# Two transformer layers with top-k sparse attention, retention and feed-forward

A Trainium2 kernel in raw Bass, and a series of changes to it. Each change is traced through the code, then its result is given.

The kernel runs `DEPTH` = 2 layers in a `Fori` loop on every engine, over 512 prompt tokens in four tiles and `NB` = 8 sample tokens in a fifth. SP streams weights through the `SLOTS` slots of `wring` and cache pages through `cring`. PE projects eight chunks tile by tile into banks `n % 2` of `ps` and issues transposes, attention and retention matmuls between the projection steps. ACT evacuates the banks and takes exponentials and roots, DVE does rotary embedding, top-k selection, gating and state updates, and Pool prepares queries and sums of squares. Counting semaphores order all of this, and SP clears the per-layer set before it lets the next layer start.

## The inputs

The reference program's inputs, by name, type and shape:

~~~text
x_prompt: float32 [1, 512, 1024]
x_sample: float32 [8, 1, 1024]
cache_k: float32 [2, 20, 128, 8, 64]
cache_v: float32 [2, 20, 128, 8, 64]
cache_kidx: float32 [2, 20, 128, 64]
state_ret: float32 [2, 8, 8, 64, 64]
page_table: int32 [8, 2]
w_in: float32 [2, 1024, 3908]
w_out: float32 [2, 1024, 1024]
g_ret: float32 [2, 512]
g_mix_pre: float32 [2, 1024]
g_mix_post: float32 [2, 1024]
g_ffn_pre: float32 [2, 1024]
g_ffn_post: float32 [2, 1024]
w_up: float32 [2, 1024, 4096]
w_down: float32 [2, 4096, 1024]
~~~

## The kernel

This version passes the check below. Parts that the changes do not touch are left out, as marked.

~~~python
import numpy as np
import concourse.bass as bass
from concourse import mybir
from contextlib import ExitStack
F32 = mybir.dt.float32
I32 = mybir.dt.int32
ALU = mybir.AluOpType
ACT = mybir.ActivationFunctionType
AX_X = mybir.AxisListType.X
D = 1024
DEPTH = 2
SEQ = 512
NB = 8
PAGE = 128
NPAGES = 2
PAST = PAGE * NPAGES
L = PAST + 1
HD = 64
NH = 8
NI = 4
FF = 4 * D
P = 128
KD = D // P
TOK = SEQ + NB
HALVES = (slice(0, SEQ // 2), slice(SEQ // 2, TOK))
WIDE = TOK - SEQ // 2
NT = SEQ // P
TILES = NT + 1
TOPK_P = min(256, SEQ // 4)
TOPK_S = min(256, L // 4)
W = 512
W_IDX = NI * HD + HD + NI
UNIT = 2048
SLOTS = 4
U_PROJ, U_OUT, U_UP = 16, 4, 8
UNITS = U_PROJ + U_OUT + 4 * U_UP
CHUNKS = 8
CONSTS = 14
FT = 16
ATT_FROM = 4 * TILES + 3
ATT_TILES = 7 * TILES - ATT_FROM
ATT_STEPS = NT * NH + 3
CSLOTS = 3
EPS = 1e-6
NEG = -1e30
MARK = -3e38
ATT_SCALE = HD ** -0.5
def rows(t):
    return P if t < NT else NB
def token_cols(t):
    return slice(t * P, t * P + rows(t))
def span(h):
    return HALVES[h].stop - HALVES[h].start
def tile_order(c):
    return [NT] + list(range(NT)) if c == CHUNKS - 1 else list(range(TILES))
def head_steps(c, i):
    slots = ATT_TILES * KD
    at = (c * TILES + i - ATT_FROM) * KD
    return [(k, (at + k) * ATT_STEPS // slots) for k in range(KD)
            if (at + k + 1) * ATT_STEPS // slots > (at + k) * ATT_STEPS // slots]
def product_items():
    both = [(m, h) for m in range(2 * FT) for h in range(2)]
    out = [("out", m, h, U_PROJ + m // 2) for h in range(2) for m in range(KD)]
    u = U_PROJ + U_OUT
    for half in range(2):
        first = [(m, h) for h in range(2) for m in range(4)] if half == 0 else both[0:8]
# ... lines 67 to 80 left out
ITEMS = product_items()
SQUARES = square_order()
# ... lines 83 to 89 left out
def counter():
    n = {}
    def up(sem):
        n[sem.num] = n.get(sem.num, 0) + 1
        return n[sem.num]
    return n, up
def build(nc, x, w_idx, w_all, gains, g_first, g_ret, cache_k, cache_v, cache_ki, state, pages, tab_cos, tab_sin,
          dmask, k_decay, q_decay, c_decay, s_gamma, ident, expand, select, diag, causal, sum_parts,
          y, k_out, v_out, ki_out, ret_out, ks_out, vs_out, kis_out, rets_out):
    ctx = ExitStack()
    with ctx:
        def sb(name, shape, dt=F32):
            return ctx.enter_context(nc.sbuf_tensor(name, shape, dt))
        x_feat = sb("x_feat", [P, KD, TOK])
# ... lines 104 to 109 left out
        at = [0]
        def part(size, **kw):
            at[0] += size
            return big[:, at[0] - size:at[0]].rearrange("p (t n) -> p t n", **kw)
# ... lines 114 to 163 left out
        op = sb("op", [P, HD]); op2 = caches[0:NB, 2048:3072].rearrange("p (h j e) -> p h j e", h=NH, j=2); o_s = s_sb[1][0:NB]
        gcol = sb("gcol", [P, 4, KD]); gfirst = sb("gfirst", [P, KD]); gret = sb("gret", [P, W])
        cosT = sb("cosT", [P, TILES, HD]); sinT = sb("sinT", [P, TILES, HD])
        dm = sb("dm", [P, NH, P]); kdec = sb("kdec", [P, NH]); qdec = sb("qdec", [P, 4, P])
        cdec = sb("cdec", [P, 4]); gam = sb("gam", [P, 1])
        idn = sb("idn", [P, P]); exps = sb("exps", [NB, 2, P]); sel = sb("sel", [P, 2, NB])
        parts = sb("parts", [P, W]); addp = sb("addp", [P, NB]); dg = sb("dg", [P, NH]); ones = sb("ones", [P, P]); eps = sb("eps", [P, 1])
        pg = sb("pg", [1, NB * NPAGES], I32)
        ps = ctx.enter_context(nc.psum_tensor("ps", [P, 8, 512], F32))
        def sem(name):
            return ctx.enter_context(nc.semaphore(name))
        const_in = sem("const_in"); zeroed = sem("zeroed"); layer_go = sem("layer_go"); y_out = sem("y_out")
        x_in = [sem(f"x_in{i}") for i in range(KD // 2)]
        pages_in = sem("pages_in")
        first_sq = sem("first_sq")
        first_sum = sem("first_sum")
        first_h = sem("first_h")
        gains_in = sem("gains_in")
        kidx_in = sem("kidx_in")
        state_in = sem("state_in")
# ... lines 184 to 187 left out
        rstd_ready = sem("rstd_ready")
        tok_mm = sem("tok_mm")
        tok_std = sem("tok_std")
        rtok_ready = sem("rtok_ready")
        h_ready = sem("h_ready")
        proj_done = sem("proj_done")
        part_mm = sem("part_mm")
        part_read = sem("part_read")
        proj_read = sem("proj_read")
        rope_done = sem("rope_done")
        tr_mm = sem("tr_mm")
        tr_read = sem("tr_read")
        ts_mm = sem("ts_mm")
        ts_read = sem("ts_read")
# ... lines 202 to 286 left out
            read = {"out": wo_read, "up0": up_read, "up1": up_read, "down0": dn0_read, "down1": dn1_read}[kind]
            return read, items_of(kind).index(before[-1]) + 1 + (2 * FT if kind == "up1" else 0)
        @block.sync
        def _(sp):
            sp.dma_start(pg[:], pages).then_inc(pages_in, 16)
            for k in range(0, KD, 2):
                sp.dma_start(x_feat[:, k:k + 2, :], x[:, k:k + 2, :]).then_inc(x_in[k // 2], 16)
            sp.wait_ge(pages_in, 16)
            page = [sp.value_load(pg[0:1, i:i + 1], min_val=0, max_val=cache_k.shape[1] - 1)
                    for i in range(NB * NPAGES)]
            with sp.Fori(0, DEPTH) as l:
                def layer(a, pat):
                    return a[bass.ds(l, 1)].rearrange(pat)
                def unit(u):
                    if u >= SLOTS:
                        sm, v = unit_used(u - SLOTS)
                        sp.wait_ge(sm, v)
                    if u < 2:
                        src = w_idx[bass.ds(l, 1), u:u + 1].rearrange("a b p n -> (a b p) n")
                        sp.dma_start(wring[u % SLOTS][:, 0:4 * W_IDX], src).then_inc(w_slot[u % SLOTS], 16)
                    else:
                        src = w_all[bass.ds(l, 1), u - 2:u - 1].rearrange("a b p n -> (a b p) n")
                        sp.dma_start(wring[u % SLOTS][:], src).then_inc(w_slot[u % SLOTS], 16)
                def cache_tile(i):
                    if i >= CSLOTS:
                        sp.wait_ge(cache_used, i - CSLOTS + 1)
                    c, b = cring[i % CSLOTS], i % NB
                    for j in range(NPAGES):
# ... lines 315 to 318 left out
                        else:
                            src = cache_v[bass.ds(l, 1), bass.ds(pid, 1)].rearrange("a b k n -> (a b k) n")
                            dst = c[:, j * W:(j + 1) * W]
                        sp.dma_start(dst, src).then_inc(c_slot[i % CSLOTS], 16)
                for u in range(4):
                    unit(u)
                sp.dma_start(gcol[:], layer(gains, "a p k n -> (a p) k n")).then_inc(gains_in, 16)
                sp.dma_start(gret[:], g_ret[bass.ds(l, 1)].to_broadcast([P, W])).then_inc(gains_in, 16)
                for b in range(NB):
                    for j in range(NPAGES):
                        src = cache_ki[bass.ds(l, 1), bass.ds(page[b * NPAGES + j], 1)].rearrange("a b d k -> (a b d) k")
                        sp.dma_start(kit[:, b, j * PAGE:(j + 1) * PAGE], src).then_inc(kidx_in, 16)
                for u in range(4, 8):
                    unit(u)
# ... lines 333 to 340 left out
                for i in range(NB + CSLOTS, 2 * NB):
                    cache_tile(i)
                sp.wait_ge(cache_used, 2 * NB)
                sp.dma_start(st, layer(state, "a p n -> (a p) n")).then_inc(state_in, 16)
                for u in range(12, UNITS):
                    unit(u)
                sp.drain().then_inc(ended, 1)
                sp.wait_ge(ended, 5)
                sp.sem_clear(cleared)
                sp.sem_inc(layer_go, 1)
            sp.dma_start(y, x_feat[:]).then_inc(y_out, 16)
            sp.wait_ge(y_out, 16)
        @block.tensor
        def _(pe):
            mm = nc.tensor.matmul
            pe.wait_ge(zeroed, 1)
            pe.wait_ge(const_in, 16 * CONSTS)
            pe.wait_ge(first_h, KD)
            counts, up = counter()
            def unit_here(u):
                pe.wait_ge(w_slot[u % SLOTS], 16 * (u // SLOTS + 1))
            def stats(norm, h):
                pe.wait_ge(sq_used, square_number(norm, h, KD - 1)[1])
                if counts.get(stat_mm.num, 0):
                    pe.wait_ge(std_ready, counts[stat_mm.num])
                mm(ps[:, 4, 0:span(h)], ones[:], ssum[:, HALVES[h]], start=True, stop=True).then_inc(stat_mm, 1)
                up(stat_mm)
            def add_parts(n):
                c = n // TILES
                pe.wait_ge(part_read, c + 1)
                width = W if c else W_IDX
                mm(ps[0:NB, n % 2, 0:width], addp[:], parts[:, 0:width], start=True, stop=True).then_inc(proj_done, 1)
            def project(c, between):
                width = W if c else W_IDX
                for i, t in enumerate(tile_order(c)):
                    n = c * TILES + i
                    if i == 0:
                        unit_here(2 * c)
                    if n >= 2:
                        pe.wait_ge(proj_read, n - 1)
                    ks = range(KD) if t < NT else (0, 2, 4, 6, 1, 3, 5, 7)
                    for j, k in enumerate(ks):
                        if i == 0 and j == (4 if t < NT else 2):
                            unit_here(2 * c + 1)
                        wt = wring[(2 * c + k // 4) % SLOTS][:, (k % 4) * width:(k % 4 + 1) * width]
                        if t < NT:
                            last = mm(ps[:, n % 2, 0:width], h_feat[:, k, token_cols(t)], wt,
                                      start=(k == 0), stop=(k == KD - 1))
                        else:
                            q4 = 32 * (k // 2)
                            last = mm(ps[q4:q4 + 32, n % 2, 0:width], h_feat[:, k, TOK - 32:TOK], wt,
                                      start=(k % 2 == 0), stop=(k % 2 == 1))
                        if j == 1 and n and (i == 0 or tile_order(c)[i - 1] == NT):
                            add_parts(n - 1)
                        if j < KD - 1:
                            between(i, j)
                    last.then_inc(proj_done if t < NT else part_mm, 1)
                    between(i, KD - 1)
            def transpose_group(z, c0, c1):
                g = counts.get(tr_mm.num, 0)
                if g >= 2:
                    pe.wait_ge(tr_read, g - 1)
                for t in range(NT):
                    last = nc.tensor.transpose(ps[0:c1 - c0, 4 + g % 2, t * P:(t + 1) * P], z[:, t, c0:c1], idn[:])
                last.then_inc(tr_mm, 1)
                up(tr_mm)
# ... lines 407 to 418 left out
            def beside_q(i, k):
# ... lines 420 to 424 left out
                if 1 <= i <= 3 and k % 2:
# ... lines 426 to 431 left out
                    mm(ps[:, 4 + j % 2, 0:(b + 1) * P], qiT[:, h // 2, b * P:(b + 1) * P], kiz[h % 2][:, 0:b + 1, :],
                       start=True, stop=True).then_inc(dot_mm, 1)
                if (i, k) == (3, KD - 1):
                    pe.wait_ge(kidx_in, 16 * NB * NPAGES)
# ... lines 436 to 479 left out
            def attend(i):
# ... lines 481 to 490 left out
                if i < NT * NH:
# ... lines 492 to 498 left out
                    mm(ps[:, 4 + i % 2, 0:(b + 1) * P], qz[b % 2][:, h, :], kT[:, h // 2, 0:(b + 1) * P],
                       start=True, stop=True).then_inc(att_mm, 1)
                if i >= 3:
                    j = i - 3
# ... lines 503 to 513 left out
                    last.then_inc(pv_mm, 1)
            def beside_heads(c, i, k):
                for slot, step in head_steps(c, i):
                    if slot == k:
                        attend(step)
            def beside_qb(i, k):
# ... lines 520 to 537 left out
                    g, q4, m = b // 4, 32 * (b % 4), NB + b
                    pe.wait_ge(c_slot[m % CSLOTS], 16 * NPAGES * (m // CSLOTS + 1))
                    for j in range(NPAGES):
                        last = mm(ps[q4:q4 + 32, 2 + g, 0:W], pts[:, 2 * g + j, q4:q4 + 32],
                                  cring[m % CSLOTS][:, j * W:(j + 1) * W], start=(j == 0), stop=(j == 1))
                    last.then_inc(cache_used, 1)
                if i >= 3:
                    beside_heads(4, i, k)
            def beside_kb(i, k):
                beside_heads(5, i, k)
                if (i, k) == (0, KD - 1):
                    pe.wait_ge(om_ready, 2)
                    for h in range(4):
                        for g in range(2):
                            last = mm(ps[:, 7, h * NB:(h + 1) * NB], vrep[:, g, h * P:(h + 1) * P], sel[:, g, :],
                                      start=(g == 0), stop=(g == 1))
                    last.then_inc(as_mm, 1)
            def chunk_scores(c):
                pe.wait_ge(qz_ready, NT + c + 1)
                for g in range(2):
                    if c:
                        pe.wait_ge(attm_ready, 2 * (c - 1) + g + 1)
                    for h in range(4 * g, 4 * g + 4):
                        last = mm(ps[:, 4 + g, (h % 4) * P:(h % 4 + 1) * P], kT[:, h // 2, c * P:(c + 1) * P],
                                  qz[c % 2][:, h, :], start=True, stop=True)
                    last.then_inc(ra_mm, 1)
# ... lines 564 to 592 left out
                    pe.wait_ge(bt_read, t)
                r = rows(t)
                for h in range(4):
                    last = nc.tensor.transpose(ps[:, 3, h * r:(h + 1) * r], zr[1][0:r, t, h * P:(h + 1) * P], idn[0:r, 0:r])
                last.then_inc(bt_mm, 1)
            def beside_vb(i, k):
                if i == 0:
                    if k == 0:
                        pe.wait_ge(rope_done, 5 * TILES)
                        pe.wait_ge(att_read, NT * NH)
                    transpose_group(zr[1] if k < 4 else zr[0], *pairs[k % 4])
                if (i, k) == (1, 3):
                    pe.wait_ge(tr_read, 19)
                    chunk_scores(0)
                if i >= 2:
                    if k == 1:
                        chunk_state(i - 2)
                    if k == 4:
                        chunk_output(i - 2)
                    if k == 5 and i >= 3:
                        chunk_turn(i - 3)
                    if k == 7:
                        chunk_scores(i - 1)
            def item(n):
# ... lines 617 to 624 left out
                for k in range(nk):
                    if kind == "up0" and m == 0:
                        pe.wait_ge(h_ready, KD * h + k + 1)
                    if nk == FT and m == 0 and h == 0:
                        half = int(kind[-1])
                        pe.wait_ge(f_ready, 2 * FT * half + 1 + max(items_of(f"up{half}").index(ITEMS.index(it)) for it in ITEMS
                                                                   if it[0] == f"up{half}" and it[1] == k))
                    last = mm(ps[:, item_bank(n), 0:span(h)], wring[u % SLOTS][:, (off + k) * P:(off + k + 1) * P],
# ... lines 633 to 672 left out
                stats(4, 1)
                next_layer(pe, l)
        @block.scalar
        def _(act):
            loads = [(gfirst[:], g_first), (idn[:], ident), (cosT[:], tab_cos), (sinT[:], tab_sin), (exps[:], expand),
                     (bias[:, 0:P], causal), (sel[:], select), (dg[:], diag), (dm[:], dmask), (kdec[:], k_decay),
                     (qdec[:], q_decay), (cdec[:], c_decay), (gam[:], s_gamma), (addp[:], sum_parts)]
            assert len(loads) == CONSTS
            for dst, src in loads:
                act.dma_start(dst, src).then_inc(const_in, 16)
            act.wait_ge(zeroed, 1)
            counts, up = counter()
            first = [ssum, pt_sbw[1][:, 0:TOK], p_sbw[1]]
            for k in range(KD):
                act.wait_ge(x_in[k // 2], 16)
                if k >= 3:
                    act.wait_ge(first_sum, k - 2)
                nc.scalar.activation(first[0 if k == 0 else 1 + k % 2][:], x_feat[:, k, :], ACT.Square).then_inc(first_sq, 1)
            act.wait_ge(const_in, 16 * CONSTS)
            for k in range(KD):
                nc.scalar.activation(h_feat[:, k, :], x_feat[:, k, :], ACT.Copy, scale=gfirst[:, k:k + 1]).then_inc(first_h, 1)
            act.wait_ge(first_h, KD)
            def square(norm, h, k, src):
# ... lines 696 to 706 left out
            def deviation(h):
                n = counts.get(std_ready.num, 0)
                act.wait_ge(stat_mm, n + 1)
                if n:
                    act.wait_ge(rstd_ready, n)
                nc.scalar.activation(std[:, HALVES[h]], ps[:, 4, 0:span(h)], ACT.Sqrt, bias=eps[:]).then_inc(std_ready, 1)
                act.wait_ge(std_ready, up(std_ready))
            def normed(norm, h, k, n):
                act.wait_ge(x_ready, n)
                nc.scalar.activation(h_feat[:, k, HALVES[h]], x_feat[:, k, HALVES[h]], ACT.Copy,
                                     scale=gcol[:, 1 if norm == 3 else 3, k:k + 1]).then_inc(h_ready, 1)
                square(norm, h, k, x_feat[:, k, HALVES[h]])
            def take_parts(c):
                n, width = c * TILES + tile_order(c).index(NT), W if c else W_IDX
                act.wait_ge(part_mm, c + 1)
                nc.scalar.activation(parts[:, 0:width], ps[:, n % 2, 0:width], ACT.Copy).then_inc(part_read, 1)
                act.wait_ge(part_read, up(part_read))
            def evacuate(c, i):
                t = tile_order(c)[i]
                n, r = c * TILES + i, rows(t)
                if t == NT and counts.get(part_read.num, 0) == c:
                    take_parts(c)
                act.wait_ge(proj_done, n + 1)
                src = ps[0:r, n % 2, 0:W if c else W_IDX]
                if c in (3, 7):
                    dst, sc = v_tok[0:r, t, :], 0
                elif c == 6:
                    dst, sc = gate[0:r, t, :], 0
                else:
                    m = {0: 0, 1: 1, 2: 2, 4: 3, 5: 4}[c] * TILES + t
                    if m >= 3:
                        act.wait_ge(rope_done, m - 2)
                    dst, sc = raw[m % 3][0:r, 0:(W if c else W_IDX - NI)], (1 if c == 5 else 0)
                    if c == 0:
                        nc.scalar.activation(wi[0:r, t, :], src[:, W_IDX - NI:W_IDX], ACT.Copy,
                                             scale=rtok[0:r, 2, t:t + 1]).then_inc(act_step, 1)
                        act.wait_ge(act_step, up(act_step))
                        src = src[:, 0:W_IDX - NI]
                nc.scalar.activation(dst, src, ACT.Copy, scale=rtok[0:r, sc, t:t + 1]).then_inc(proj_read, 1)
                act.wait_ge(proj_read, up(proj_read))
                if c == 6:
                    if t >= 3:
                        act.wait_ge(gate_ready, t - 2)
                    elif t == 0:
                        act.wait_ge(rope_done, 5 * TILES)
                    nc.scalar.activation(raw[t % 3][0:r], gate[0:r, t, :], ACT.Exp, scale=-1.0).then_inc(gate_exp, 1)
                    act.wait_ge(gate_exp, up(gate_exp))
            def take_groups(dsts):
                for d in dsts:
                    act.wait_ge(tr_mm, counts.get(tr_read.num, 0) + 1)
                    src = ps[:, 4 + counts.get(tr_read.num, 0) % 2, :]
                    if d is kiz:
                        keys = src[0:HD].rearrange("p (b n) -> p b n", n=P)
                        nc.scalar.activation(kiz[0][0:HD], keys, ACT.Copy).then_inc(act_step, 1)
                        act.wait_ge(act_step, up(act_step))
                        nc.scalar.activation(kiz[1][HD:P], keys, ACT.Copy).then_inc(tr_read, 1)
                        act.wait_ge(tr_read, up(tr_read))
                    else:
                        nc.scalar.activation(d, src, ACT.Copy).then_inc(tr_read, 1)
                        act.wait_ge(tr_read, up(tr_read))
            def attend(i):
                if i >= 11 and (i - 11) % NH == 0:
                    block_out((i - 11) // NH)
                if 2 <= i < NT * NH + 2:
# ... lines 771 to 774 left out
                    n = (j // NH + 1) * P
                    nc.scalar.activation(pt_sb[j % 2][:, 0:n], ps[:, 2 + j % 2, 0:n], ACT.Copy).then_inc(pt_ready, 1)
                    act.wait_ge(pt_ready, up(pt_ready))
                if i < NT * NH:
# ... lines 779 to 784 left out
            def block_out(b):
                act.wait_ge(pv_mm, NH * (b + 1))
                nc.scalar.activation(mix[:, 0:4, b * P:(b + 1) * P], ps[:, 6 + b % 2, :].rearrange("p (h n) -> p h n", h=4),
                                     ACT.Copy).then_inc(blk_read, 1)
                act.wait_ge(blk_read, up(blk_read))
            def gn_root(t):
                act.wait_ge(gvar_ready, t + 1)
                r = rows(t)
                nc.scalar.activation(gn_var[0:r, t, :], gn_var[0:r, t, :], ACT.Sqrt, bias=eps[0:r], scale=1.0 / HD).then_inc(gstd_ready, 1)
                act.wait_ge(gstd_ready, up(gstd_ready))
            def turned(t):
# ... lines 796 to 805 left out
            with act.Fori(0, DEPTH) as l:
# ... lines 807 to 820 left out
                act.dma_start(ki_out[bass.ds(l, 1)].rearrange("a (t p) n -> p (a t) n", p=P), zr[0][:, 0:NT, NI * HD:(NI + 1) * HD]).then_inc(out_ki, 16)
                act.dma_start(kis_out[bass.ds(l, 1)].rearrange("a p n -> (a p) n"), zr[0][0:NB, NT, NI * HD:(NI + 1) * HD]).then_inc(out_ki, 16)
                for j in range(3 * NI):
                    b = 1 + j // NI
# ... lines 825 to 835 left out
                act.wait_ge(wm_mm, 1)
                nc.scalar.activation(wm[:], ps[:, 6, 64:64 + 2 * NB].rearrange("p (g b) -> p g b", g=2), ACT.Copy).then_inc(wm_ready, 1)
                act.wait_ge(wm_ready, up(wm_ready))
                evacuate(2, 0)
# ... lines 840 to 842 left out
                q_s = ps[:, 7, 0:4 * NB].rearrange("p (h b) -> p b h", b=NB)
                nc.scalar.activation(qs[0:HD, :, 0:103:34], q_s[0:HD], ACT.Copy).then_inc(act_step, 1)
                act.wait_ge(act_step, up(act_step))
                nc.scalar.activation(qs[HD:P, :, 1:104:34], q_s[HD:P], ACT.Copy).then_inc(ts_read, 1)
                act.wait_ge(ts_read, up(ts_read))
                for i in range(2, TILES):
# ... lines 849 to 852 left out
                act.wait_ge(ts_mm, 3)
                nc.scalar.activation(kTs[:], ps[:, 7, 0:4 * NB].rearrange("p (h b) -> p h b", b=NB), ACT.Copy).then_inc(ts_read, 1)
                act.wait_ge(ts_read, up(ts_read))
                act.dma_start(k_out[bass.ds(l, 1)].rearrange("a (t p) n -> p (a t) n", p=P), zr[0][:, 0:NT, :]).then_inc(out_k, 16)
                act.dma_start(ks_out[bass.ds(l, 1)].rearrange("a p n -> (a p) n"), zr[0][0:NB, NT, :]).then_inc(out_k, 16)
                evacuate(3, 2)
                evacuate(3, 3)
# ... lines 860 to 868 left out
                for g in range(2):
                    nc.scalar.activation(vrep[:, g, :], ps[:, 6 + g, :], ACT.Copy).then_inc(vrep_ready, 1)
                    act.wait_ge(vrep_ready, up(vrep_ready))
                evacuate(4, 0)
                act.wait_ge(spt_mm, 1)
                nc.scalar.activation(pts[:], ps[:, 6, :].rearrange("p (i n) -> p i n", n=P), ACT.Copy).then_inc(spt_ready, 1)
                act.wait_ge(spt_ready, up(spt_ready))
                evacuate(4, 1)
                for n in range(ATT_FROM, 7 * TILES):
                    c, i = divmod(n, TILES)
                    for s, (slot, step) in enumerate(head_steps(c, i)):
                        attend(step)
                        if s == 0:
                            evacuate((n - 1) // TILES, (n - 1) % TILES)
                            if (c, i) == (5, 1):
                                act.wait_ge(as_mm, 1)
                                nc.scalar.activation(mix[:, 0:4, SEQ:TOK], ps[:, 7, 0:4 * NB].rearrange("p (h b) -> p h b", b=NB), ACT.Copy).then_inc(as_read, 1)
                                act.wait_ge(as_read, up(as_read))
                    if i == TILES - 1:
                        take_parts(c)
                evacuate(6, TILES - 1)
                block_out(NT - 1)
                take_groups([qT[:, h, :] for h in range(4)] + [kT[:, h, :] for h in range(4)])
                act.wait_ge(out_v, 32)
                evacuate(7, 0)
                zq = zr[1][0:NB, NT, :].rearrange("b (r d) -> b r d", d=32)
                zk = zr[0][0:NB, NT, :].rearrange("b (r d) -> b r d", d=32)
                vv = v_tok[0:NB, NT, :].rearrange("b (r d) -> b r d", d=HD)
                act.dma_start(qr[:], zq).then_inc(bounce, 16)
# ... lines 898 to 974 left out
        def _(dve):
# ... lines 976 to 999 left out
            def rope(c, i):
                j, nh = {0: 0, 1: 1, 2: 2, 4: 3, 5: 4}[c], (NH if c else NI + 1)
                z, t, r = zr[j % 2], i, rows(i)
                dve.wait_ge(proj_read, c * TILES + t + 1)
                a = raw[(j * TILES + t) % 3][0:r, 0:nh * HD].rearrange("p (h d) -> p h d", d=HD)
                zt = z[0:r, t, 0:nh * HD]
                t2 = rope_tmp[0:r, 0:nh * HD].rearrange("p (h d) -> p h d", d=HD)
                cs = cosT[0:r, t:t + 1, :].to_broadcast([r, nh, HD])
                sn = sinT[0:r, t:t + 1, :].to_broadcast([r, nh, HD])
                v.tensor_tensor(zt.rearrange("p (h d) -> p h d", d=HD), a, cs, ALU.mult).then_inc(dve_step, 1)
                dve.wait_ge(dve_step, up(dve_step))
                v.tensor_tensor(t2[:, :, 0:32], a[:, :, 32:64], sn[:, :, 0:32], ALU.mult).then_inc(dve_step, 1)
                dve.wait_ge(dve_step, up(dve_step))
                v.tensor_tensor(t2[:, :, 32:64], a[:, :, 0:32], sn[:, :, 32:64], ALU.mult).then_inc(dve_step, 1)
                dve.wait_ge(dve_step, up(dve_step))
                v.tensor_tensor(zt, zt, rope_tmp[0:r, 0:nh * HD], ALU.add).then_inc(rope_done, 1)
                dve.wait_ge(rope_done, up(rope_done))
# ... lines 1017 to 1029 left out
            def select_top(w, t8, rounds):
                for _ in range(rounds):
                    v.max(t8, w).then_inc(dve_step, 1)
                    dve.wait_ge(dve_step, up(dve_step))
                    v.match_replace(w, t8, w, MARK).then_inc(dve_step, 1)
                    dve.wait_ge(dve_step, up(dve_step))
            def block_mask(b):
                v.tensor_scalar(sc[b], sc[b], MARK, NEG, ALU.not_equal, ALU.mult).then_inc(bias_ready, 1)
                dve.wait_ge(bias_ready, up(bias_ready))
# ... lines 1039 to 1058 left out
            def sigmoid(t, part):
                r = rows(t)
                e = raw[t % 3][0:r]
                if part == 0:
                    dve.wait_ge(gate_exp, t + 1)
                    v.tensor_scalar(e, e, 1.0, None, ALU.add).then_inc(dve_step, 1)
                    dve.wait_ge(dve_step, up(dve_step))
                if part < 2:
                    lo = e[:, part * W // 2:(part + 1) * W // 2]
                    v.reciprocal(lo, lo).then_inc(dve_step, 1)
                    dve.wait_ge(dve_step, up(dve_step))
                if part == 2:
                    dve.wait_ge(gain_ready, t + 1)
                    v.tensor_tensor(gate[0:r, t, :], gate[0:r, t, :], e, ALU.mult).then_inc(gate_ready, 1)
                    dve.wait_ge(gate_ready, up(gate_ready))
            def decayed_keys(t):
                v.tensor_tensor(kbd[:, t, :].rearrange("p (h d) -> p h d", d=HD), zr[0][:, t, :].rearrange("p (h d) -> p h d", d=HD),
                                kdec[:].rearrange("p (h o) -> p h o", o=1).to_broadcast([P, NH, HD]), ALU.mult).then_inc(kbd_ready, 1)
                dve.wait_ge(kbd_ready, up(kbd_ready))
            stv = st[:].rearrange("p (d e) -> p d e", e=HD)
            def sample_state(q):
                d8 = slice(8 * q, 8 * q + 8)
                tv = rt[0][:].rearrange("p (d e) -> p d e", e=HD)
                if q == 0:
                    dve.wait_ge(bounce, 64)
                    dve.wait_ge(state_in, 16)
                v.tensor_tensor(tv, kr[:, d8].rearrange("p (d o) -> p d o", o=1).to_broadcast([P, 8, HD]),
                                vr[:].rearrange("p (o e) -> p o e", o=1).to_broadcast([P, 8, HD]), ALU.mult).then_inc(dve_step, 1)
                dve.wait_ge(dve_step, up(dve_step))
                sq = st[:, 512 * q:512 * (q + 1)]
                done = sret_ready if q == 3 else dve_step
                v.scalar_tensor_tensor(sq, sq, gam[:], rt[0][:], ALU.mult, ALU.add).then_inc(done, 1)
                dve.wait_ge(done, up(done))
                v.tensor_tensor(tv, stv[:, d8, :], qr[:, d8].rearrange("p (d o) -> p d o", o=1).to_broadcast([P, 8, HD]), ALU.mult).then_inc(dve_step, 1)
                dve.wait_ge(dve_step, up(dve_step))
                dst = op[:] if q == 0 else rt[1][:, 0:HD]
                v.tensor_reduce(dst, rt[0][:].rearrange("p (d e) -> p e d", e=HD), AX_X, ALU.add).then_inc(dve_step, 1)
                dve.wait_ge(dve_step, up(dve_step))
                if q:
                    done = sopart if q == 3 else dve_step
                    v.tensor_tensor(op[:], op[:], rt[1][:, 0:HD], ALU.add).then_inc(done, 1)
                    dve.wait_ge(done, up(done))
            def decay_scores(c):
                for g in range(2):
                    dve.wait_ge(ra_mm, 2 * c + g + 1)
                    if c and g == 0:
                        dve.wait_ge(o_mm, c)
                    v.tensor_tensor(attm[:, 4 * g:4 * g + 4, :], ps[:, 4 + g, :].rearrange("p (h n) -> p h n", h=4),
                                    dm[:, 4 * g:4 * g + 4, :], ALU.mult).then_inc(attm_ready, 1)
                    dve.wait_ge(attm_ready, up(attm_ready))
# ... lines 1109 to 1154 left out
            def update(g, h, k):
                hc = HALVES[h]
                v.scalar_tensor_tensor(upd[:, hc], osb[:, k, hc], gcol[:, g, k:k + 1], rstd_post[:, hc], ALU.mult, ALU.mult).then_inc(dve_step, 1)
                dve.wait_ge(dve_step, up(dve_step))
                v.tensor_tensor(x_feat[:, k, hc], x_feat[:, k, hc], upd[:, hc], ALU.add).then_inc(x_ready, 1)
                dve.wait_ge(x_ready, up(x_ready))
            def relu(n):
# ... lines 1162 to 1173 left out
            with dve.Fori(0, DEPTH) as l:
# ... lines 1175 to 1177 left out
                dve.wait_ge(dve_step, up(dve_step))
                v.tensor_scalar(rtok[:, 1, :], rtok[:, 0, :], HD ** -0.5, None, ALU.mult).then_inc(dve_step, 1)
                dve.wait_ge(dve_step, up(dve_step))
                v.tensor_scalar(rtok[:, 2, :], rtok[:, 0, :], NI ** -0.5 * HD ** -0.5, None, ALU.mult).then_inc(rtok_ready, 1)
                dve.wait_ge(rtok_ready, up(rtok_ready))
                for i in range(TILES):
# ... lines 1184 to 1204 left out
                v.tensor_copy(works[:], ps[0:NB, 6, P:P + L]).then_inc(ssc_read, 1)
                dve.wait_ge(ssc_read, up(ssc_read))
                select_top(works[:], tops[:], TOPK_S // 8)
                v.tensor_scalar(bias_s[:], works[:], MARK, NEG, ALU.not_equal, ALU.mult).then_inc(sbias_ready, 1)
                dve.wait_ge(sbias_ready, up(sbias_ready))
                rope(2, 2)
                select_top(sc[2], top8[:], 6)
                rope(2, 3)
                select_top(sc[2], top8[:], 6)
                rope(2, 4)
                select_top(sc[2], top8[:], TOPK_P // 8 - 12)
                block_mask(2)
                select_top(sc[3], top8[:], TOPK_P // 8)
                block_mask(3)
                for g in range(2):
                    dve.wait_ge(cache_used, 4 * g + 4)
                    v.reduce_max(mxs[:, g:g + 1], ps[:, 2 + g, 0:L], AX_X).then_inc(dve_step, 1)
                    dve.wait_ge(dve_step, up(dve_step))
                    v.tensor_scalar(nms[:, g:g + 1], mxs[:, g:g + 1], -ATT_SCALE, None, ALU.mult).then_inc(smx_ready, 1)
                    dve.wait_ge(smx_ready, up(smx_ready))
                for g in range(2):
                    dve.wait_ge(sp_exp, g + 1)
                    v.reciprocal(ris[:, g:g + 1], sms[:, g:g + 1]).then_inc(dve_step, 1)
                    dve.wait_ge(dve_step, up(dve_step))
                    v.tensor_scalar(ps_s[:, g, :], ps_s[:, g, :], ris[:, g:g + 1], None, ALU.mult).then_inc(sp_ready, 1)
                    dve.wait_ge(sp_ready, up(sp_ready))
                dve.wait_ge(tr_mm, 7)
                rope(4, 0)
                rope(4, 1)
                for g in range(2):
                    dve.wait_ge(cache_used, NB + 4 * g + 4)
                    dve.wait_ge(vrep_ready, g + 1)
                    v.scalar_tensor_tensor(vrep[:, g, :], vrep[:, g, :], ps_s[:, g, PAST:L], ps[:, 2 + g, :],
                                           ALU.mult, ALU.add).then_inc(dve_step, 1)
                    dve.wait_ge(dve_step, up(dve_step))
                    vg = vrep[:, g, :].rearrange("p (h d) -> p h d", d=HD)
                    v.tensor_tensor(vg, vg, dg[:].rearrange("p (h o) -> p h o", o=1).to_broadcast([P, NH, HD]), ALU.mult).then_inc(om_ready, 1)
                    dve.wait_ge(om_ready, up(om_ready))
                for n in range(ATT_FROM, 7 * TILES):
# ... lines 1244 to 1247 left out
                        dve.wait_ge(ts_mm, 3)
                    steps = head_steps(c, i)
                    for s, (slot, step) in enumerate(steps):
                        attend(step)
                        if s == 0 and n <= 6 * TILES:
                            rope((n - 1) // TILES, (n - 1) % TILES)
                        if n > 6 * TILES:
                            sigmoid(i - 1, min(s, 2))
                            if s == len(steps) - 1:
                                for part in range(len(steps), 3):
                                    sigmoid(i - 1, part)
                                decayed_keys(i - 1)
                sigmoid(TILES - 1, 0)
                sigmoid(TILES - 1, 1)
                sigmoid(TILES - 1, 2)
                decay_scores(0)
                sample_state(0)
                sample_state(1)
                for c in range(NT):
                    next_state(c)
                    centre(c)
                    if c < NT - 1:
# ... lines 1270 to 1311 left out
        def _(pool):
            pool.wait_ge(zeroed, 1)
            counts, up = counter()
            def queries(b):
                blk = slice((b % 4) * P, (b % 4 + 1) * P)
                q = qz[b % 2]
                nc.gpsimd.tensor_copy(q[0:HD, 0:NH:2, :], qT[0:HD, :, blk]).then_inc(pool_step, 1)
                pool.wait_ge(pool_step, up(pool_step))
                nc.gpsimd.tensor_copy(q[HD:P, 1:NH:2, :], qT[HD:P, :, blk]).then_inc(qz_ready, 1)
                pool.wait_ge(qz_ready, up(qz_ready))
            def centred_squares(t):
                r = rows(t)
                pool.wait_ge(o_read, t + 1)
                if t:
                    pool.wait_ge(gvar_ready, t)
                nc.gpsimd.tensor_tensor(osq[0:r], zr[1][0:r, t, :], zr[1][0:r, t, :], ALU.mult).then_inc(osq_ready, 1)
                pool.wait_ge(osq_ready, up(osq_ready))
            with pool.Fori(0, DEPTH) as l:
                counts.clear()
                pool.wait_ge(tr_read, 7)
                queries(0)
                queries(1)
                pool.wait_ge(ts_read, 3)
                for b in range(NB):
                    if b >= CSLOTS:
                        pool.wait_ge(cache_used, b - CSLOTS + 1)
                    kc = cring[b % CSLOTS][:].rearrange("p (h k) -> p h k", k=L)
                    nc.gpsimd.tensor_copy(kc[:, :, PAST], kTs[:, :, b]).then_inc(knew_done, 1)
                    pool.wait_ge(knew_done, up(knew_done))
                for b in range(2, NT):
                    pool.wait_ge(att_mm, NH * (b - 1))
                    queries(b)
                pool.wait_ge(gains_in, 32)
                for t in range(TILES):
                    r = rows(t)
                    pool.wait_ge(gate_exp, t + 1)
                    nc.gpsimd.tensor_tensor(gate[0:r, t, :], gate[0:r, t, :], gret[0:r, :], ALU.mult).then_inc(gain_ready, 1)
                    pool.wait_ge(gain_ready, up(gain_ready))
                pool.wait_ge(tr_read, 15)
                pool.wait_ge(att_mm, NH * NT)
                queries(NT)
                queries(NT + 1)
                for c in range(NT):
                    centred_squares(c)
                    if c < 2:
                        pool.wait_ge(ra_mm, 2 * (c + 1))
                        queries(NT + 2 + c)
                centred_squares(NT)
                for norm, h, k in SQUARES:
                    pool.wait_ge(sq_ready, square_number(norm, h, k)[0])
                    if k:
                        hc = HALVES[h]
                        added = square_number(norm, h, k)[1]
                        nc.gpsimd.tensor_tensor(ssum[:, hc], ssum[:, hc], sqr[added % 2][:, 0:span(h)], ALU.add).then_inc(sq_used, 1)
                        pool.wait_ge(sq_used, up(sq_used))
                next_layer(pool, l)
def constants():
# ... lines 1369 to 1383 left out
    for b in range(NB):
        expand[b, b // 4, 32 * (b % 4):32 * (b % 4) + 32] = 1.0
    diag = np.zeros((P, NH), f)
    for r in range(P):
        if r % 32 < NH:
            diag[r, r % 32] = 1.0
    sum_parts = np.zeros((P, NB), f)
    for q4 in range(32 - NB, P, 32):
        sum_parts[q4:q4 + NB] = np.eye(NB)
    return dict(
        sum_parts=sum_parts, tab_cos=np.concatenate([c, c], -1), tab_sin=np.concatenate([-s, s], -1), dmask=dmask.astype(f),
        k_decay=np.exp((P - 1.0 - i)[:, None] * lg[None, :]).astype(f), q_decay=qdec.astype(f),
        c_decay=np.exp(P * lg[pair]).astype(f),
        s_gamma=np.exp(lg[(np.arange(P) // 2) % NH]).astype(f)[:, None], ident=np.eye(P, dtype=f),
        expand=expand, select=np.ascontiguousarray(expand.transpose(2, 1, 0)), diag=diag,
        causal=np.where(i[None, :] <= i[:, None], 0.0, NEG).astype(f))
def kernel(x_prompt, x_sample, cache_k, cache_v, cache_kidx, state_ret, page_table, w_in, w_out, g_ret,
# ... lines 1401 to 1403 left out
    A = lambda a: np.asarray(a)
# ... lines 1405 to 1438 left out
    for name, a in arrays.items():
        a = np.ascontiguousarray(a)
        given[f"in_{name}"] = a
        args[name] = nc.dram_tensor(f"in_{name}", a.shape, mybir.dt.from_np(a.dtype), kind="ExternalInput").ap()
    for name, shape in outs.items():
        args[name] = nc.dram_tensor(f"o_{name}", shape, F32, kind="ExternalOutput").ap()
# ... lines 1445 to 1454 left out
~~~

## The check

Each version is built for the chip and then run in the instruction-level simulator with its race detector on. The run must end, and the outputs must be finite and agree with the reference within bounds. A version can fail by a data race (a PSUM bank conflict among them), a semaphore race, a deadlock, NaN or inf, wrong values, a read of memory that it has not written, or a refusal by the build. The simulator fills memory that was never written with NaN and refuses most reads of bytes that still belong to an earlier tile.

## Change 1, to the kernel above

~~~diff
--- before.py
+++ after.py
@@ -1228,6 +1228,8 @@
                     dve.wait_ge(dve_step, up(dve_step))
                     v.tensor_scalar(ps_s[:, g, :], ps_s[:, g, :], ris[:, g:g + 1], None, ALU.mult).then_inc(sp_ready, 1)
                     dve.wait_ge(sp_ready, up(sp_ready))
+                select_top(sc[3], top8[:], TOPK_P // 8 - 10)
+                block_mask(3)
                 dve.wait_ge(tr_mm, 7)
                 rope(4, 0)
                 rope(4, 1)
@@ -1251,12 +1253,12 @@
                         attend(step)
                         if s == 0 and n <= 6 * TILES:
                             rope((n - 1) // TILES, (n - 1) % TILES)
-                        if n > 6 * TILES:
-                            sigmoid(i - 1, min(s, 2))
-                            if s == len(steps) - 1:
-                                for part in range(len(steps), 3):
-                                    sigmoid(i - 1, part)
-                                decayed_keys(i - 1)
+                        if n > 6 * TILES and s < 3:
+                            sigmoid(i - 1, s)
+                    if n > 6 * TILES:
+                        for part in range(len(steps), 3):
+                            sigmoid(i - 1, part)
+                        decayed_keys(i - 1)
                 sigmoid(TILES - 1, 0)
                 sigmoid(TILES - 1, 1)
                 sigmoid(TILES - 1, 2)
~~~

The change adds `TOPK_P // 8 - 10` rounds of `select_top` on `sc[3]` and a `block_mask(3)` after the `sp_ready` loop, and moves the closing `sigmoid` parts and `decayed_keys` out of the step loop. Two things are to be checked: whether `sc[3]` holds the mask of exactly its top `TOPK_P` scores when attention reads it, and whether each `sigmoid` part runs exactly once per tile.

`TOPK_P // 8` is 16. Each `select_top` round takes eight maxima with `v.max(t8, w)` and writes `MARK` over them with `v.match_replace`, so the sixteen rounds printed earlier mark 128 entries per row of `sc[3]`. The first `block_mask(3)` computes `not_equal` to `MARK` times `NEG`: those 128 entries become 0 and all others -1e30. The added six rounds run on this mask and no longer on scores. Their maxima are the zeros, so 48 zeros become `MARK`. The second `block_mask(3)` returns 0 for those 48 and turns the other 80 zeros into -1e30.

The `attend(step)` calls from `ATT_FROM` on stand below this in the DVE program. The queries of the fourth prompt block therefore attend to 48 keys instead of 128.

`head_steps` gives 35 steps to 96 slots, which is three steps for each `n` from 31 to 34. `sigmoid(i - 1, s)` runs for `s` = 0, 1, 2, `range(3, 3)` is empty, and `decayed_keys` runs once. Each part runs once per tile, so the damage lies in the mask alone.

Verdict: it gives wrong values.

Result: the version gave wrong values.

~~~text
output 0 (1, 512, 1024): relative error 1.453e-01 (under 2e-2 is asked for); farthest at (0, 476, 747): -2.8929638862609863 for 0.45325738191604614
output 1 (8, 1, 1024): relative error 3.712e-06 (under 2e-2 is asked for); farthest at (7, 0, 277): -1.6203281879425049 for -1.620365858078003
output 2 (2, 1, 512, 8, 64): relative error 7.443e-02 (under 2e-2 is asked for); farthest at (1, 0, 494, 4, 44): -1.6583091020584106 for -0.6159830093383789
output 3 (2, 1, 512, 8, 64): relative error 7.477e-02 (under 2e-2 is asked for); farthest at (1, 0, 456, 1, 49): -0.31394627690315247 for -1.3152029514312744
output 4 (2, 1, 512, 64): relative error 7.478e-02 (under 2e-2 is asked for); farthest at (1, 0, 472, 11): 0.5447189807891846 for -0.399270623922348
[cut]
~~~

## Change 2, to the kernel above

This one passes the check and is taken as given; a later change starts from it.

~~~diff
--- before.py
+++ after.py
@@ -35,7 +35,7 @@
 U_PROJ, U_OUT, U_UP = 16, 4, 8
 UNITS = U_PROJ + U_OUT + 4 * U_UP
 CHUNKS = 8
-CONSTS = 14
+CONSTS = 13
 FT = 16
 ATT_FROM = 4 * TILES + 3
 ATT_TILES = 7 * TILES - ATT_FROM
@@ -94,7 +94,7 @@
         return n[sem.num]
     return n, up
 def build(nc, x, w_idx, w_all, gains, g_first, g_ret, cache_k, cache_v, cache_ki, state, pages, tab_cos, tab_sin,
-          dmask, k_decay, q_decay, c_decay, s_gamma, ident, expand, select, diag, causal, sum_parts,
+          dmask, k_decay, q_decay, c_decay, s_gamma, ident, expand, select, diag, causal,
           y, k_out, v_out, ki_out, ret_out, ks_out, vs_out, kis_out, rets_out):
     ctx = ExitStack()
     with ctx:
@@ -365,11 +365,6 @@
                     pe.wait_ge(std_ready, counts[stat_mm.num])
                 mm(ps[:, 4, 0:span(h)], ones[:], ssum[:, HALVES[h]], start=True, stop=True).then_inc(stat_mm, 1)
                 up(stat_mm)
-            def add_parts(n):
-                c = n // TILES
-                pe.wait_ge(part_read, c + 1)
-                width = W if c else W_IDX
-                mm(ps[0:NB, n % 2, 0:width], addp[:], parts[:, 0:width], start=True, stop=True).then_inc(proj_done, 1)
             def project(c, between):
                 width = W if c else W_IDX
                 for i, t in enumerate(tile_order(c)):
@@ -378,23 +373,15 @@
                         unit_here(2 * c)
                     if n >= 2:
                         pe.wait_ge(proj_read, n - 1)
-                    ks = range(KD) if t < NT else (0, 2, 4, 6, 1, 3, 5, 7)
-                    for j, k in enumerate(ks):
-                        if i == 0 and j == (4 if t < NT else 2):
+                    for k in range(KD):
+                        if i == 0 and k == 4:
                             unit_here(2 * c + 1)
                         wt = wring[(2 * c + k // 4) % SLOTS][:, (k % 4) * width:(k % 4 + 1) * width]
-                        if t < NT:
-                            last = mm(ps[:, n % 2, 0:width], h_feat[:, k, token_cols(t)], wt,
-                                      start=(k == 0), stop=(k == KD - 1))
-                        else:
-                            q4 = 32 * (k // 2)
-                            last = mm(ps[q4:q4 + 32, n % 2, 0:width], h_feat[:, k, TOK - 32:TOK], wt,
-                                      start=(k % 2 == 0), stop=(k % 2 == 1))
-                        if j == 1 and n and (i == 0 or tile_order(c)[i - 1] == NT):
-                            add_parts(n - 1)
-                        if j < KD - 1:
-                            between(i, j)
-                    last.then_inc(proj_done if t < NT else part_mm, 1)
+                        last = mm(ps[0:rows(t), n % 2, 0:width], h_feat[:, k, token_cols(t)], wt,
+                                  start=(k == 0), stop=(k == KD - 1))
+                        if k < KD - 1:
+                            between(i, k)
+                    last.then_inc(proj_done, 1)
                     between(i, KD - 1)
             def transpose_group(z, c0, c1):
                 g = counts.get(tr_mm.num, 0)
@@ -541,8 +528,7 @@
                         last = mm(ps[q4:q4 + 32, 2 + g, 0:W], pts[:, 2 * g + j, q4:q4 + 32],
                                   cring[m % CSLOTS][:, j * W:(j + 1) * W], start=(j == 0), stop=(j == 1))
                     last.then_inc(cache_used, 1)
-                if i >= 3:
-                    beside_heads(4, i, k)
+                beside_heads(4, i, k) if i >= 3 else None
             def beside_kb(i, k):
                 beside_heads(5, i, k)
                 if (i, k) == (0, KD - 1):
@@ -676,7 +662,7 @@
         def _(act):
             loads = [(gfirst[:], g_first), (idn[:], ident), (cosT[:], tab_cos), (sinT[:], tab_sin), (exps[:], expand),
                      (bias[:, 0:P], causal), (sel[:], select), (dg[:], diag), (dm[:], dmask), (kdec[:], k_decay),
-                     (qdec[:], q_decay), (cdec[:], c_decay), (gam[:], s_gamma), (addp[:], sum_parts)]
+                     (qdec[:], q_decay), (cdec[:], c_decay), (gam[:], s_gamma)]
             assert len(loads) == CONSTS
             for dst, src in loads:
                 act.dma_start(dst, src).then_inc(const_in, 16)
@@ -716,16 +702,9 @@
                 nc.scalar.activation(h_feat[:, k, HALVES[h]], x_feat[:, k, HALVES[h]], ACT.Copy,
                                      scale=gcol[:, 1 if norm == 3 else 3, k:k + 1]).then_inc(h_ready, 1)
                 square(norm, h, k, x_feat[:, k, HALVES[h]])
-            def take_parts(c):
-                n, width = c * TILES + tile_order(c).index(NT), W if c else W_IDX
-                act.wait_ge(part_mm, c + 1)
-                nc.scalar.activation(parts[:, 0:width], ps[:, n % 2, 0:width], ACT.Copy).then_inc(part_read, 1)
-                act.wait_ge(part_read, up(part_read))
             def evacuate(c, i):
                 t = tile_order(c)[i]
                 n, r = c * TILES + i, rows(t)
-                if t == NT and counts.get(part_read.num, 0) == c:
-                    take_parts(c)
                 act.wait_ge(proj_done, n + 1)
                 src = ps[0:r, n % 2, 0:W if c else W_IDX]
                 if c in (3, 7):
@@ -884,8 +863,6 @@
                                 act.wait_ge(as_mm, 1)
                                 nc.scalar.activation(mix[:, 0:4, SEQ:TOK], ps[:, 7, 0:4 * NB].rearrange("p (h b) -> p h b", b=NB), ACT.Copy).then_inc(as_read, 1)
                                 act.wait_ge(as_read, up(as_read))
-                    if i == TILES - 1:
-                        take_parts(c)
                 evacuate(6, TILES - 1)
                 block_out(NT - 1)
                 take_groups([qT[:, h, :] for h in range(4)] + [kT[:, h, :] for h in range(4)])
@@ -1387,11 +1364,8 @@
     for r in range(P):
         if r % 32 < NH:
             diag[r, r % 32] = 1.0
-    sum_parts = np.zeros((P, NB), f)
-    for q4 in range(32 - NB, P, 32):
-        sum_parts[q4:q4 + NB] = np.eye(NB)
     return dict(
-        sum_parts=sum_parts, tab_cos=np.concatenate([c, c], -1), tab_sin=np.concatenate([-s, s], -1), dmask=dmask.astype(f),
+        tab_cos=np.concatenate([c, c], -1), tab_sin=np.concatenate([-s, s], -1), dmask=dmask.astype(f),
         k_decay=np.exp((P - 1.0 - i)[:, None] * lg[None, :]).astype(f), q_decay=qdec.astype(f),
         c_decay=np.exp(P * lg[pair]).astype(f),
         s_gamma=np.exp(lg[(np.arange(P) // 2) % NH]).astype(f)[:, None], ident=np.eye(P, dtype=f),
~~~

## Change 3, on top of change 2

This one passes the check and is taken as given; a later change starts from it.

~~~diff
--- before.py
+++ after.py
@@ -167,7 +167,7 @@
         dm = sb("dm", [P, NH, P]); kdec = sb("kdec", [P, NH]); qdec = sb("qdec", [P, 4, P])
         cdec = sb("cdec", [P, 4]); gam = sb("gam", [P, 1])
         idn = sb("idn", [P, P]); exps = sb("exps", [NB, 2, P]); sel = sb("sel", [P, 2, NB])
-        parts = sb("parts", [P, W]); addp = sb("addp", [P, NB]); dg = sb("dg", [P, NH]); ones = sb("ones", [P, P]); eps = sb("eps", [P, 1])
+        dg = sb("dg", [P, NH]); ones = sb("ones", [P, P]); eps = sb("eps", [P, 1])
         pg = sb("pg", [1, NB * NPAGES], I32)
         ps = ctx.enter_context(nc.psum_tensor("ps", [P, 8, 512], F32))
         def sem(name):
@@ -191,8 +191,6 @@
         rtok_ready = sem("rtok_ready")
         h_ready = sem("h_ready")
         proj_done = sem("proj_done")
-        part_mm = sem("part_mm")
-        part_read = sem("part_read")
         proj_read = sem("proj_read")
         rope_done = sem("rope_done")
         tr_mm = sem("tr_mm")
~~~

## Change 4, to the kernel above

~~~diff
--- before.py
+++ after.py
@@ -596,12 +596,14 @@
                     last = nc.tensor.transpose(ps[:, 3, h * r:(h + 1) * r], zr[1][0:r, t, h * P:(h + 1) * P], idn[0:r, 0:r])
                 last.then_inc(bt_mm, 1)
             def beside_vb(i, k):
-                if i == 0:
-                    if k == 0:
+                if i == 0 and k % 2:
+                    if k == 1:
                         pe.wait_ge(rope_done, 5 * TILES)
                         pe.wait_ge(att_read, NT * NH)
-                    transpose_group(zr[1] if k < 4 else zr[0], *pairs[k % 4])
-                if (i, k) == (1, 3):
+                    transpose_group(zr[1], *pairs[k // 2])
+                if i == 1 and k < 4:
+                    transpose_group(zr[0], *pairs[k])
+                if (i, k) == (1, 5):
                     pe.wait_ge(tr_read, 19)
                     chunk_scores(0)
                 if i >= 2:
@@ -888,7 +890,9 @@
                         take_parts(c)
                 evacuate(6, TILES - 1)
                 block_out(NT - 1)
-                take_groups([qT[:, h, :] for h in range(4)] + [kT[:, h, :] for h in range(4)])
+                take_groups([qT[:, h, :] for h in range(4)])
+                take_parts(7)
+                take_groups([kT[:, h, :] for h in range(4)])
                 act.wait_ge(out_v, 32)
                 evacuate(7, 0)
                 zq = zr[1][0:NB, NT, :].rearrange("b (r d) -> b r d", d=32)
~~~

The change spreads the last chunk's transposes over two tiles, `zr[1]` in the first and `zr[0]` in the second, moves `chunk_scores(0)` to slot 5, and calls `take_parts(7)` between the `qT` and `kT` groups. Two things are to be checked: whether `part_read` and `tr_read` advance without a circular wait between the engines, and whether `chunk_scores(0)` reads completed `kT` and `qz`.

`tr_read` 19 is awaited once chunk 7's eight groups are issued, so eleven precede them. In the first tile PE runs `add_parts(34)` at `j == 1`, then groups 12 to 15 at slots 1, 3, 5 and 7; `part_mm` reaches 8 before slot 7. ACT's `evacuate(6, TILES - 1)` gets `proj_done` 35 from `add_parts(34)`, and the `qT` groups bring `tr_read` to 15. `take_parts(7)` needs `part_mm` 8, already given, and sets `part_read` 8. That increment follows `add_parts(34)` in PE's matmul order, so `parts` is free to be rewritten.

In the second tile slot 0 issues group 16, which needs `tr_read` 14. `add_parts(35)` finds `part_read` 8, and groups 17 to 19 follow. ACT takes all four into `kT`. `evacuate(7, 0)` finds the count at 8, not 7, skips `take_parts` and meets `proj_done` 36. No circle closes.

`chunk_scores(0)` at slot 5 follows all eight groups. `tr_read` 19 covers `kT`. Its wait for `qz_ready` 5 is met by `queries(NT)`, which Pool runs after `tr_read` 15, so `qz[0]` holds the new queries.

Verdict: it passes the check.

Result: the version passed the check.

## Change 5, on top of change 3

~~~diff
--- before.py
+++ after.py
@@ -173,7 +173,7 @@
         def sem(name):
             return ctx.enter_context(nc.semaphore(name))
         const_in = sem("const_in"); zeroed = sem("zeroed"); layer_go = sem("layer_go"); y_out = sem("y_out")
-        x_in = [sem(f"x_in{i}") for i in range(KD // 2)]
+        x_in = sem("x_in")
         pages_in = sem("pages_in")
         first_sq = sem("first_sq")
         first_sum = sem("first_sum")
@@ -288,7 +288,7 @@
         def _(sp):
             sp.dma_start(pg[:], pages).then_inc(pages_in, 16)
             for k in range(0, KD, 2):
-                sp.dma_start(x_feat[:, k:k + 2, :], x[:, k:k + 2, :]).then_inc(x_in[k // 2], 16)
+                sp.dma_start(x_feat[:, k:k + 2, :], x[:, k:k + 2, :]).then_inc(x_in, 16)
             sp.wait_ge(pages_in, 16)
             page = [sp.value_load(pg[0:1, i:i + 1], min_val=0, max_val=cache_k.shape[1] - 1)
                     for i in range(NB * NPAGES)]
@@ -668,7 +668,7 @@
             counts, up = counter()
             first = [ssum, pt_sbw[1][:, 0:TOK], p_sbw[1]]
             for k in range(KD):
-                act.wait_ge(x_in[k // 2], 16)
+                act.wait_ge(x_in, 16 * (k // 2 + 1))
                 if k >= 3:
                     act.wait_ge(first_sum, k - 2)
                 nc.scalar.activation(first[0 if k == 0 else 1 + k % 2][:], x_feat[:, k, :], ACT.Square).then_inc(first_sq, 1)
@@ -1232,10 +1232,10 @@
                                 for part in range(len(steps), 3):
                                     sigmoid(i - 1, part)
                                 decayed_keys(i - 1)
+                decay_scores(0)
                 sigmoid(TILES - 1, 0)
                 sigmoid(TILES - 1, 1)
                 sigmoid(TILES - 1, 2)
-                decay_scores(0)
                 sample_state(0)
                 sample_state(1)
                 for c in range(NT):
~~~

The change replaces the list of `x_in` semaphores with one that the activation engine awaits at rising multiples of 16, and moves `decay_scores(0)` ahead of the last tile's `sigmoid` calls. Two things are to be checked: whether `x_in` at `16 * (k // 2 + 1)` means that slice `k` of `x_feat` has landed, and whether `ra_mm` can reach 2 before `sigmoid(TILES - 1, 0)` runs.

`KD // 2` is 4: SP issues four loads of `x_feat` with no wait between them, each with `.then_inc(x_in, 16)`. ACT awaits 16 for `k` = 0 and 1, then 32, 48 and 64. The Trainium skill's page "DMA: Bandwidth & Descriptors" says that a load's 16 consists of increments tied to separate engines, that completion is not FIFO per issuing engine, and that loads in flight on one semaphore fill each other's count. Increments of the three later loads can therefore satisfy `act.wait_ge(x_in, 16 * (k // 2 + 1))` at `k` = 0 while part of the first load is still outstanding. The `ACT.Square` behind it then reads bytes of `x_feat[:, 0, :]` that have not landed. Only 64 names a definite set of loads.

`chunk_scores(0)` adds both `ra_mm` increments after `qz_ready` 5. Pool's fifth `queries` call follows `gate_exp` 5, and the `evacuate` giving that asks `gate_ready` for 2, supplied by tiles 0 and 1. The last `sigmoid` is not needed for that count. That move sits inside the layer loop, while the broken wait stands ahead of it at start-up.

Verdict: it fails with a semaphore race.

Result: the version failed with a semaphore race.

~~~text
SemaphoreRace: Activation (I-3377) waits for semaphore $104 x_in >= 16, which can be met by SP (I-53) (incremented it to 16) and also by SP (I-56) (incremented it to 64): on hardware the wait may pass after either.
~~~

## Change 6, to the kernel above

~~~diff
--- before.py
+++ after.py
@@ -54,10 +54,13 @@
 def tile_order(c):
     return [NT] + list(range(NT)) if c == CHUNKS - 1 else list(range(TILES))
 def head_steps(c, i):
-    slots = ATT_TILES * KD
-    at = (c * TILES + i - ATT_FROM) * KD
-    return [(k, (at + k) * ATT_STEPS // slots) for k in range(KD)
-            if (at + k + 1) * ATT_STEPS // slots > (at + k) * ATT_STEPS // slots]
+    def done(n, k):
+        tiles = range(ATT_FROM, 7 * TILES)
+        cost = [KD * (2 if m % TILES < NT else 1) for m in tiles]
+        here = sum(cost[0:n - ATT_FROM]) + k * cost[n - ATT_FROM] // KD
+        return here * ATT_STEPS // sum(cost)
+    n = c * TILES + i
+    return [(k, done(n, k)) for k in range(KD) if done(n, k + 1) > done(n, k)]
 def product_items():
     both = [(m, h) for m in range(2 * FT) for h in range(2)]
     out = [("out", m, h, U_PROJ + m // 2) for h in range(2) for m in range(KD)]
@@ -174,6 +177,7 @@
             return ctx.enter_context(nc.semaphore(name))
         const_in = sem("const_in"); zeroed = sem("zeroed"); layer_go = sem("layer_go"); y_out = sem("y_out")
         x_in = [sem(f"x_in{i}") for i in range(KD // 2)]
+        first_w = sem("first_w")
         pages_in = sem("pages_in")
         first_sq = sem("first_sq")
         first_sum = sem("first_sum")
~~~

The change makes `head_steps` share out the attention steps by a per-tile cost, two for a full tile and one for the sample tile, and declares a semaphore `first_w`. Two things are to be checked: whether every tile from `ATT_FROM` on gets a step, so that each `evacuate` and `rope` is issued, and whether each tile's `sigmoid` parts run exactly once under the new step counts.

The costs for `n` = 23 to 34 are 16 for a full tile and 8 for the sample tile, 168 in all, so a unit carries 35/168 of a step. The running floors at the tile ends are 3, 5, 8, 11, 15, 18, 20, 23, 26, 30, 33 and 35. The tiles get 3, 2, 3, 3, 4, 3, 2, 3, 3, 4, 3 and 2 steps. None gets zero, so the `s == 0` branch issues each `evacuate`, and each `rope` up to `n` = 30.

The `sigmoid` parts run for `n` = 31 to 34, with 3, 4, 3 and 2 steps. At `n` = 32, `sigmoid(i - 1, min(s, 2))` is called with `s` = 0, 1, 2, 3, which gives parts 0, 1, 2 and 2 for tile 1. Part 2 is `v.tensor_tensor(gate[0:r, t, :], gate[0:r, t, :], e, ALU.mult)` in place, so tile 1's gate is multiplied by its sigmoid twice.

`gate_ready` also stands at 3 after tile 1 instead of 2, but the second product has by then spoiled the values. Tokens 128 to 255 carry a squared sigmoid into everything behind the gate.

Verdict: it gives wrong values.

Result: the version gave wrong values.

~~~text
output 0 (1, 512, 1024): relative error 1.104e-01 (under 2e-2 is asked for); farthest at (0, 156, 399): -2.6307077407836914 for -0.43952178955078125
output 1 (8, 1, 1024): relative error 3.712e-06 (under 2e-2 is asked for); farthest at (7, 0, 277): -1.6203281879425049 for -1.620365858078003
output 2 (2, 1, 512, 8, 64): relative error 5.281e-02 (under 2e-2 is asked for); farthest at (1, 0, 225, 4, 54): -0.3402940034866333 for -1.0756818056106567
output 3 (2, 1, 512, 8, 64): relative error 5.274e-02 (under 2e-2 is asked for); farthest at (1, 0, 156, 5, 41): -0.8143771290779114 for -1.4908031225204468
output 4 (2, 1, 512, 64): relative error 5.182e-02 (under 2e-2 is asked for); farthest at (1, 0, 143, 40): -1.053906798362732 for -1.7848241329193115
[cut]
~~~

## Change 7, to the kernel above

~~~diff
--- before.py
+++ after.py
@@ -1208,20 +1208,20 @@
                 v.tensor_scalar(bias_s[:], works[:], MARK, NEG, ALU.not_equal, ALU.mult).then_inc(sbias_ready, 1)
                 dve.wait_ge(sbias_ready, up(sbias_ready))
                 rope(2, 2)
-                select_top(sc[2], top8[:], 6)
+                select_top(sc[2], top8[:], 3)
                 rope(2, 3)
-                select_top(sc[2], top8[:], 6)
+                select_top(sc[2], top8[:], 3)
                 rope(2, 4)
-                select_top(sc[2], top8[:], TOPK_P // 8 - 12)
+                select_top(sc[2], top8[:], TOPK_P // 8 - 6)
                 block_mask(2)
-                select_top(sc[3], top8[:], TOPK_P // 8)
-                block_mask(3)
+                select_top(sc[3], top8[:], 8)
                 for g in range(2):
                     dve.wait_ge(cache_used, 4 * g + 4)
                     v.reduce_max(mxs[:, g:g + 1], ps[:, 2 + g, 0:L], AX_X).then_inc(dve_step, 1)
                     dve.wait_ge(dve_step, up(dve_step))
                     v.tensor_scalar(nms[:, g:g + 1], mxs[:, g:g + 1], -ATT_SCALE, None, ALU.mult).then_inc(smx_ready, 1)
                     dve.wait_ge(smx_ready, up(smx_ready))
+                select_top(sc[3], top8[:], 2)
                 for g in range(2):
                     dve.wait_ge(sp_exp, g + 1)
                     v.reciprocal(ris[:, g:g + 1], sms[:, g:g + 1]).then_inc(dve_step, 1)
~~~

The change regroups the `select_top` rounds on `sc[2]`, splits those on `sc[3]` into 8 and 2 around the `smx_ready` loop, and removes the `block_mask(3)` call shown there. Two things are to be checked: whether `sc[2]` receives `TOPK_P // 8` rounds before `block_mask(2)`, and whether `sc[3]` is fully selected and masked, with `bias_ready` incremented, before attention uses it.

`TOPK_P // 8` is 16. On `sc[2]` the rounds are now 3, 3 and `TOPK_P // 8 - 6` = 10, which add up to 16 before `block_mask(2)`. DVE waits on `dve_step` after every `v.max` and `v.match_replace`, so the rounds are a chain whatever `rope` call lies between them. `sc[2]` gets its 128 marks and its mask.

On `sc[3]` the rounds are 8 before the `smx_ready` loop and 2 after it, ten in all, which mark 80 entries per row instead of 128. The `block_mask(3)` that followed is removed, and with it the step that turns `MARK` into 0 and everything else into `NEG`, and its `bias_ready` increment, which no printed line outside `block_mask` awaits.

The loop from `ATT_FROM` then reaches attention with `sc[3]` holding -3e38 at the 80 best keys and scores elsewhere. A mask would hold 0 at the 128 best keys and -1e30 elsewhere. As an additive bias this shuts out the strongest keys and lets unselected ones in, so the fourth prompt block, queries 384 to 511, attends to the wrong keys.

Verdict: it gives wrong values.

Result: the version gave wrong values.

~~~text
output 0 (1, 512, 1024): relative error 1.246e-01 (under 2e-2 is asked for); farthest at (0, 424, 1003): -0.49296844005584717 for -3.260678291320801
output 1 (8, 1, 1024): relative error 3.712e-06 (under 2e-2 is asked for); farthest at (7, 0, 277): -1.6203281879425049 for -1.620365858078003
output 2 (2, 1, 512, 8, 64): relative error 6.571e-02 (under 2e-2 is asked for); farthest at (1, 0, 467, 7, 0): -0.9063115119934082 for -0.012391358613967896
output 3 (2, 1, 512, 8, 64): relative error 6.573e-02 (under 2e-2 is asked for); farthest at (1, 0, 435, 0, 62): -1.1619466543197632 for -0.2770472466945648
output 4 (2, 1, 512, 64): relative error 6.549e-02 (under 2e-2 is asked for); farthest at (1, 0, 440, 36): -0.9728783369064331 for -1.7544441223144531
[cut]
~~~
